# A change to a kernel

A Trainium2 kernel in raw Bass. Each change is traced through the code before it is run; then its result is given, and at the end why.

## The inputs

From the reference program:

~~~python
D_MODEL = 1024
BATCH = 1
SEQ = 512
DEPTH = 2
GRID_W = 64
CTX_LEN = 256
N_MIXERS = 4
HEAD_DIM = 64
ATTN_SCALE = HEAD_DIM ** -0.5
ROPE_THETA = 10000.0
NORM_EPS = 1e-6
Q_BLOCK = 128
N_MOD = 6
DA_HEADS = D_MODEL // (2 * HEAD_DIM)
NA_HEADS = D_MODEL // HEAD_DIM
NA_ROWS_MAX = 8
NA_COLS = 16
LRU_WIDTH = D_MODEL
LRU_BLOCK = 256
LRU_BLOCKS = LRU_WIDTH // LRU_BLOCK
LRU_CONV = 4
LRU_C = 8.0
GQA_Q_HEADS = D_MODEL // HEAD_DIM
GQA_KV_HEADS = GQA_Q_HEADS // 4
D_FF = 4 * D_MODEL
N_META = 16
BLOCK = 128
WINDOW = 128
RET_HEADS = 8
RET_QK_DIM = D_MODEL // 16
RET_V_DIM = D_MODEL // 8
ATT_Q_HEADS = 8
ATT_KV_HEADS = 2
ATT_GROUP = ATT_Q_HEADS // ATT_KV_HEADS
ATT_HEAD_DIM = D_MODEL // 16
ROPE_DIM = ATT_HEAD_DIM // 4
ROPE_THETA_2 = 500000.0
XPOS_THETA = 10000.0
D_FF_2 = 4 * D_MODEL
EPS = 1e-6
NEG_INF = -1e30
RET_QK = RET_HEADS * RET_QK_DIM
RET_V = RET_HEADS * RET_V_DIM
ATT_Q = ATT_Q_HEADS * ATT_HEAD_DIM
ATT_KV = ATT_KV_HEADS * ATT_HEAD_DIM
def setup_inputs(seed=0):
    out = dict(first_inputs(seed))
    for name, value in second_inputs(seed + 1).items():
        if name != "x":
            out[name + "_2"] = value
    return out
def setup_inputs(seed=0):
    import zlib
    import numpy as np
    out = dict(_drawn_inputs(seed))
    spreads = {}
    factors = {'norm1_g': 7.991,
     'a_q_norm_g': 8.0,
     'a_k_norm_g': 8.0,
     'a_lambda_q1': 4.96,
     'a_lambda_k1': 7.683,
     'a_lambda_q2': 4.882,
     'a_lambda_k2': 6.884,
     'a_subln_g': 3.7,
     'b_q_norm_g': 8.0,
     'b_k_norm_g': 8.0,
     'b_rpb': 23.563,
     'norm_mix_post_2': 7.536,
     'norm_ff_pre_2': 2.99,
     'norm_ff_post_2': 9.009,
     'attn_sink_2': 8.0}
    for name, (base, spread) in spreads.items():
        noise = np.random.default_rng([zlib.crc32(name.encode()), seed]).standard_normal(out[name].shape)
        drawn = base * np.exp(spread * noise) if base else spread * noise
        out[name] = jnp.asarray(drawn.astype(out[name].dtype))
    for name, factor in factors.items():
        out[name] = (out[name] * factor).astype(out[name].dtype)
    return out
~~~

## The kernel

This version passes the check below. Parts that the changes do not touch are left out, as marked.

~~~python
# ... lines 1 to 3 stand in the diff
from concourse import mybir
F32 = mybir.dt.float32
F32R = mybir.dt.float32r
ALU = mybir.AluOpType
ACT = mybir.ActivationFunctionType
AX = mybir.AxisListType.X
P = 128
D = 1024
KT = D // P
N_LAT, N_CTX, N_META = 512, 256, 16
N_ALL = N_LAT + N_CTX
N_HYB = N_META + N_LAT
HD = 64
# ... lines 17 to 19 left out
NEG = -1e30
LAM_INIT = 0.8 - 0.6 * float(np.exp(-0.3 * 0))
REL_W = N_LAT + N_HYB
# ... lines 23 to 32 left out
class Line:
    def __init__(self, sem, depth=0):
        self.sem, self.count, self.steps, self.seen, self.depth = sem, 0, [], {}, depth
    def wait(self, *marks):
        for m in marks:
            if m is None:
                continue
            if isinstance(m, list):
                self.wait(*m)
                continue
            sem, value = m
            if self.seen.get(id(sem), 0) < value:
                self.seen[id(sem)] = value
                self.steps.append(lambda e, s=sem, v=value: e.wait_ge(s, v))
    def do(self, emit, *after):
        self.wait(*after)
        if self.depth and self.count >= self.depth:
            self.wait((self.sem, self.count - self.depth + 1))
        self.count += 1
        self.steps.append(lambda e: emit(e).then_inc(self.sem, 1))
        return (self.sem, self.count)
    def group(self, emits, *after):
        self.wait(*after)
        self.steps += emits[:-1]
        return self.do(emits[-1])
    def now(self):
        return (self.sem, self.count)
    def run(self, engine):
        for step in self.steps:
            step(engine)
class Dma:
    def __init__(self, line):
        self.line, self.counts = line, {}
    def load(self, sem, out, in_, *after):
        self.line.wait(*after)
        self.line.steps.append(lambda e: e.dma_start(out, in_).then_inc(sem, 16))
        self.counts[id(sem)] = self.counts.get(id(sem), 0) + 16
# ... lines 70 to 76 stand in the diff
        if n == N_HYB:
            self.spans = [(0, n // 2, 0), (n // 2, n, 512)]
        else:
            self.spans = [(a, min(a + 512, n), a) for a in range(0, n, 512)]
        self.tiles = [(a, min(P, n - a)) for a in range(0, n, P)]
    def psum(self, pair):
        if self.n == N_HYB:
            return pair.rearrange("p (b c) -> p b c", b=2)[:, :, 0:self.n // 2]
        return pair[:, 0:self.n]
    def sbuf(self, ap):
        if self.n == N_HYB:
            return ap.rearrange("p (b c) -> p b c", b=2)
        return ap
def spread(ap, n):
    return bass.AP(ap.tensor, ap.offset, [list(ap.ap[0]), [0, n]])
def program(nc, t, stop=None):
    stack = ExitStack()
    with stack:
        base = nc.sbuf_base + (-nc.sbuf_base) % 64
        limit = nc.sbuf_top
        def sb(name, shape, dt, offset):
            size = int(np.prod(shape[1:])) * 4
# ... lines 99 to 105 stand in the diff
        o_h = o_x + KT * (N_META + N_ALL) * 4
        HB = KT * N_ALL * 4
# ... lines 108 to 110 left out
        o_lcl = o_scr + 6 * N_ALL * 4
# ... lines 112 to 116 left out
        SCR = sb("scratch", [P, 6, N_ALL], F32, o_scr)
        con_at = [o_con]
        def con(name, cols):
            ap = sb(name, [P, cols], F32, con_at[0])
            con_at[0] += -(-cols * 4 // 32) * 32
            return ap
# ... lines 123 to 133 stand in the diff
        LAMN = con("neg_lambda", 1)
        SUBG = con("subln_gain", 1)
# ... lines 136 to 138 left out
        HI_ = con("head_inverse_rms", 2 * 48)
# ... lines 140 to 145 left out
        def vec(name, j=0, n=1):
            return VEC[:, VEC_COLS[name] + j:VEC_COLS[name] + j + n]
        pairs = [Bank(nc.alloc_psum_tensor(f"pair{i}", [P, 1024], F32)[:, :]) for i in range(3)]
        STAT = Bank(nc.alloc_psum_tensor("stat", [P, 512], F32)[:, :])
        OUT = Bank(nc.alloc_psum_tensor("attn_out", [P, 512], F32)[:, :])
        def sem(name):
            return stack.enter_context(nc.semaphore(name))
# ... lines 153 to 158 stand in the diff
            "H_HI": sb("h_hi", [P, KT, N_ALL], F32R, o_h),
            "H_LO": sb("h_lo", [P, KT, N_ALL], F32R, o_h + HB),
            "OT": sb("attn_out_T", [P, KT, N_ALL], F32, o_r),
            "QK": [sb(f"qk{i}", [P, 4, N_ALL], F32, o_r + HB + i * 4 * N_ALL * 4) for i in range(2)],
            "V": [sb(f"v{i}", [P, 6, 256], F32, o_r + HB + 8 * N_ALL * 4 + i * 6 * 256 * 4) for i in range(2)],
            "HID": [sb(f"hidden_{n}", [P, KT, N_ALL], F32R, o_r + i * HB) for i, n in enumerate(("hi", "lo"))],
            "LCL": sb("axial_table", [P, 1024], F32, o_lcl),
# ... lines 166 to 175 stand in the diff
            "RK": sb("ret_k", [P, 2, N_HYB], F32, o_z + 2 * HYB),
            "RV": [sb(f"ret_v{i}", [P, 5, 256], F32, o_z + 4 * HYB + i * 5120) for i in range(2)],
# ... lines 178 to 183 left out
            "AON": sb("win_rows", [P, 5, P], F32, o_z + 6 * HYB + 2560),
# ... lines 185 to 193 left out
        if stop == "MEM":
# ... lines 195 to 201 stand in the diff
            for b in pairs + [STAT, OUT]:
                b.free = []
            def fence():
                marks = [x.now() for x in lines]
                for x in (act, dve, pool):
                    x.wait(*[m for m in marks if m[1] > 0])
# ... lines 208 to 219 left out
            def split_up_to(i):
                while split_done[0] <= i and split_done[0] < len(order):
                    n = split_done[0]
                    split_done[0] += 1
                    issue_up_to(n)
                    if not order[n][1]:
                        continue
                    s = split_no[n] = n_split[0]
                    n_split[0] += 1
                    kt = order[n][0].shape[1] // P
                    r = raw[n % N_RAW][:, 0:kt, :]
                    h, l = whi[s % N_SPLIT][:, 0:kt, :], wlo[s % N_SPLIT][:, 0:kt, :]
                    a = act.do(lambda e: e.activation(h, r, ACT.Copy), raw_mark[n], split_free.get(s - N_SPLIT))
                    d = dve.do(lambda e: e.tensor_tensor(l, r, h.bitcast(F32), ALU.subtract), a)
                    split_mark[s] = [a, d]
                    raw_free[n] = [a, d]
                    issue_up_to(n + N_RAW)
            def weight(src, split=True):
                n = len(used)
# ... lines 239 to 245 stand in the diff
                    return n, raw[n % N_RAW], None, raw_mark[n]
                s = split_no[n]
                return s, whi[s % N_SPLIT], wlo[s % N_SPLIT], split_mark[s]
            def used_raw(n, mark):
                raw_free[n] = [mark]
                issue_up_to(n + N_RAW)
# ... lines 252 to 284 stand in the diff
                def __init__(self, tok):
                    self.tok, self.k, self.pending, self.first = tok, 0, None, True
                def add(self, x, mark):
                    self.flush()
                    j = sq_turn[0] % 2
                    sq_turn[0] += 1
                    sq = SCR[:, 4 + j, 0:self.tok.n]
                    m = act.do(lambda e: e.activation(sq, x, ACT.Square), mark, sq_free[j])
                    self.pending = (sq, j, m)
# ... lines 294 to 330 left out
            def normalise(pair, mark, x_of, gain_of, shift_of, segs, hhi, hlo, hfree=None):
# ... lines 332 to 358 left out
                return marks
            def split_tile(hi, lo, x, *after):
# ... lines 361 to 373 stand in the diff
            def finish_program():
                marks = [x.now() for x in lines]
                m = wdma.load(s_out, t["out"], X[:, :, N_META:N_META + N_LAT], *marks)
                sp.wait(m)
                return used, (pe, act, dve, pool, sp)
            m_in = [aux.load(s_in, SHARED[:, :], t["con_shared"]),
# ... lines 380 to 383 left out
                    aux.load(s_in, X[:, :, N_META + N_LAT:], t["ctx"])][-1]
            m_expo = pool.do(lambda e: e.memset(EXPO[:, :], -0.5))
# ... lines 386 to 393 stand in the diff
            lam = SCR[:, 0, 0:256].rearrange("p (a c) -> p a c", a=4)
# ... lines 395 to 398 left out
            m = dve.do(lambda e: e.tensor_tensor(SMALL[:, 4:5], SMALL[:, 3:4], SMALL[:, 2:3], ALU.subtract), m)
# ... lines 400 to 420 stand in the diff
            def gain_scale(layer, norm, v):
# ... lines 422 to 433 left out
            def x_all(k, n):
                return X[:, k, XM:XM + n]
# ... lines 436 to 443 left out
            def add_residual(layer, v, k, pair, mp, n):
                for a, b, s in segments(n):
                    m = dve.do(lambda e, a=a, b=b, s=s: e.scalar_tensor_tensor(
                        out=x_all(k, n)[:, a:b], in0=pair.view[:, a:b], scalar=mod(layer, v, k, s),
                        in1=x_all(k, n)[:, a:b], op0=ALU.mult, op1=ALU.add), mp, mod_mark[layer], x_read[0])
                pair.free = [m]
                return m
            x_read = [None]
            def project_heads(w, g, qk_buf, v_buf, h_ready, layer, n_q, free):
# ... lines 453 to 468 left out
                def rotate(x, m, kind, hh):
# ... lines 470 to 478 left out
                    marks["r2"] = m4
                    return m4
# ... lines 481 to 487 stand in the diff
                        j = sq_turn[0] % 2
# ... lines 489 to 492 left out
                        pair.free = [msq]
# ... lines 494 to 500 stand in the diff
                        pend.append((rest, (sq, j, msq, m, kind, hh, x)))
# ... lines 502 to 508 stand in the diff
                    pair.free = [m]
                    marks["v"] = m
                    if hh == 0:
                        marks[args[4], args[5]] = f(*args)
                        nq, c48 = len(tok[0].tiles), 48
# ... lines 514 to 524 left out
                        hi = HI_[:, 48 * b:48 * b + 48]
                        m = pool.do(lambda e: e.tensor_tensor(hi, HS[:, 0:48], EXPO[:, 0:48], ALU.pow), m, *free)
                        hs_read[0] = m
# ... lines 528 to 534 stand in the diff
                    for i, (lo, n) in enumerate(Tokens(N_ALL).tiles):
# ... lines 536 to 541 left out
                    m = dve.do(lambda e, x=x, pair=pair: e.tensor_tensor(x, x, pair.view[:, 0:N_ALL], ALU.mult),
# ... lines 543 to 558 stand in the diff
                    hh, qt = units[i]
                    k0 = 0 if qt < 4 else N_LAT
# ... lines 561 to 563 left out
                    ms = []
# ... lines 565 to 575 stand in the diff
                            sm(2 + mp_), sm(mp_), sc[:, mp_:mp_ + 1], -1.0, ALU.mult, ALU.mult), m)
                        pr = SCR[:, mp_, k0:N_ALL]
                        m = act.do(lambda e, pr=pr, pair=pair, mp_=mp_: e.activation(
                            pr, pair.view[:, k0:N_ALL], ACT.Exp, bias=sm(2 + mp_), scale=sc[:, mp_:mp_ + 1],
# ... lines 580 to 585 stand in the diff
                    p0, p1 = SCR[:, 0, k0:N_ALL], SCR[:, 1, k0:N_ALL]
# ... lines 587 to 592 left out
                def values(i, mw):
# ... lines 594 to 601 left out
                    slot["W", i % 2] = m
# ... lines 603 to 612 stand in the diff
                    m = pool.do(lambda e: e.tensor_tensor(sm(11), sm(10), EXPO[:, 0:1], ALU.pow), m)
                    m = dve.do(lambda e: e.tensor_scalar(A["BIAS"][:, 0:P], OUT.view[:, 0:P], sm(11), None, ALU.mult), m)
                    OUT.free = [m]
# ... lines 616 to 628 stand in the diff
                late = None
                for i in range(len(units)):
                    nxt = scores(i + 1) if i + 1 < len(units) else None
                    if late:
# ... lines 633 to 643 stand in the diff
# ... lines 644 to 655 left out
                def scores(i):
# ... lines 657 to 666 left out
# ... lines 667 to 676 stand in the diff
                        out=s_[:, 0:N_LAT], in0=pair.view[:, 0:N_LAT], scalar=sc, in1=bd,
# ... lines 678 to 684 left out
                    m = act.do(lambda e: e.activation(p_, s_[:, :], ACT.Exp, bias=sm(0), accum_out=sm(1)),
# ... lines 686 to 691 stand in the diff
# ... lines 692 to 696 left out
# ... lines 697 to 707 stand in the diff
                    slot["small", i % 2] = m
                    m_on = m
# ... lines 710 to 722 stand in the diff
                late = None
                for i in range(len(units)):
                    nxt = scores(i + 1) if i + 1 < len(units) else None
                    if late:
# ... lines 727 to 764 stand in the diff
                n = tok.n
                for q in range(4):
                    hm = []
                    hfree = pe.now()
                    for m in range(KT):
# ... lines 770 to 776 left out
                        ms = dve.do(lambda e, tmp=tmp, sq=sq: e.tensor_tensor(sq, tmp, tmp, ALU.mult), ma,
# ... lines 778 to 825 left out
            U_HI, U_LO, TAB, TMP, OR, OA, MO = (A[n] for n in ("U_HI", "U_LO", "TAB", "TMP", "OR", "OA", "MO"))
            tok = Tokens(N_HYB)
            row_tiles = [(N_META + P * i, P) for i in range(4)] + [(0, N_META)]
# ... lines 829 to 835 stand in the diff
            def rotate(x, m, perm, cos, sin, j, m_tab):
                pair = take()
                mp = pe.group([lambda e, lo=lo, hi=hi, at=at: e.matmul(pair.view[:, at:at + hi - lo], perm, x[:, lo:hi],
                                                                       start=True, stop=True)
                               for lo, hi, at in tok.spans], m, *pair.free)
                r1, r2 = TMP[:, j, :], TMP[:, 2 + j, :]
                m2 = dve.do(lambda e: e.tensor_tensor(tok.sbuf(r1), tok.psum(pair.view), tok.sbuf(sin), ALU.mult),
                            mp, m_tab, slot.get(("r2", j)))
# ... lines 844 to 847 left out
# ... lines 848 to 854 stand in the diff
# ... lines 855 to 868 left out
            def hybrid_layer(layer, stats, m_tab):
# ... lines 870 to 1018 left out
                def win_values(i, mw):
# ... lines 1020 to 1044 left out
                    m = dve.do(lambda e: e.tensor_scalar(A["AON"][0:nq, qi, HD * sub:HD * sub + HD], OUT.view[0:nq, 0:HD],
                                                         sm2, None, ALU.mult), mp, slot.get(("AON", qi)))
                    OUT.free = [m]
                    slot["small", i % 2] = m
# ... lines 1049 to 1058 stand in the diff
                late = None
                for i in range(len(units)):
                    nxt = win_scores(i + 1) if i + 1 < len(units) else None
# ... lines 1062 to 1068 left out
                for m_ in range(KT):
# ... lines 1070 to 1074 left out
                    mb = dve.do(lambda e, s1=s1, pair=pair: e.tensor_tensor(tok.sbuf(s1), tok.psum(pair.view),
# ... lines 1076 to 1085 left out
                for m_ in range(KT):
# ... lines 1087 to 1089 left out
                    for s_, gate, wo, xh, xl, kt, rdy in (
# ... lines 1091 to 1097 left out
                        mb = dve.do(lambda e, s_=s_, pair=pair: e.tensor_tensor(tok.sbuf(s_), tok.psum(pair.view),
# ... lines 1099 to 1143 left out
        order, _ = emit_all([], stop)
        _, (pe, act, dve, pool, sp) = emit_all(list(order), stop)
# ... lines 1146 to 1161 left out
def tiles_of(w):
    k, n = w.shape
    kt = min(k // P, KT)
    w = w.reshape(k // (kt * P), kt, P, n // P, P).transpose(0, 3, 2, 1, 4)
    return np.ascontiguousarray(w.reshape(-1, P, kt * P))
# ... lines 1167 to 1176 left out
    return np.ascontiguousarray(np.concatenate(parts, axis=1))
def shape_constants():
# ... lines 1179 to 1185 left out
    axial = swap(i ^ 1)
    xpos = swap(np.where(d < 32, i + 32, i - 32))
    rope = swap(np.where(d < 8, i + 8, np.where(d < 16, i - 8, i)))
    col = np.arange(GRID_W)
    start = np.clip(col - 8, 0, GRID_W - 16)
    inside = (col[None, :] >= start[:, None]) & (col[None, :] < start[:, None] + 16)
    inside = np.tile(inside, (2, 1)).astype(f)
    j = np.arange(3 * P)[None, :]
    near = np.where(np.abs(j - P - i[:, None]) <= P, 0.0, NEG).astype(f)
    meta_q = 112 + np.arange(P)[:, None]
# ... lines 1196 to 1203 stand in the diff
    ang = ang[:, d // 2].T.astype(f)
# ... lines 1205 to 1208 left out
    xc, xs = np.cos(ang), np.sin(ang) * np.where(d < 32, -1, 1)[:, None]
    fr = (f(500000.0) ** (-np.arange(0, 16, 2, dtype=f) / f(16))).astype(f)
    ang = fr[d % 8][:, None] * pos[None, :]
    turned = (d < 16)[:, None]
# ... lines 1213 to 1219 stand in the diff
    out = shape_constants()
# ... lines 1221 to 1223 left out
    rows = lambda x: np.ascontiguousarray(x.reshape(-1, KT, P).transpose(2, 1, 0))
    out["x"], out["ctx"], out["meta"] = rows(a["x"][0]), rows(a["ctx"][0]), rows(a["meta_tokens_2"])
    flat = np.concatenate([np.zeros(P, np.float32), a["b_rpb"].reshape(-1), np.zeros(P, np.float32)])
# ... lines 1227 to 1233 stand in the diff
        out[f"w_mlp2_{i}"] = tiles_of(a["w_mlp2"][i])
# ... lines 1235 to 1258 left out
~~~

## The check

Each version is built for the chip and then run in the instruction-level simulator with its race detector on. The run must end, and the outputs must be finite and agree with the reference within bounds. A version can fail by a data race, a semaphore race, a deadlock, NaN or inf, wrong values, a read of memory that it has not written, or a refusal by the build. The simulator fills memory that was never written with NaN and refuses most reads of bytes that still belong to an earlier tile. The race detector takes semaphore waits and drains, with what follows from them, as order. Queue order serves between TensorE's matmuls and transposes, except in the row-tile case below; on another engine it does not order a compute instruction's write after an earlier compute instruction's read, whatever the distance. It also counts as data races, when nothing orders them, two engines on one PSUM bank and 32-partition quadrant, reads included; two matmuls from different row tiles of one tiling mode into one bank and quadrant; and two Pool instructions in which different Q7 cores both read or both write the same 16 partitions, the cores being counted from each operand's start partition. A wait on an engine's compute instruction covers its earlier compute instructions. Most reads of SBUF or PSUM bytes last written under another tensor's name are refused, padding included.

## Change 1, to the kernel above

~~~diff
--- before.py
+++ after.py
@@ -1,3 +1,4 @@
+import itertools
 from contextlib import ExitStack
 import numpy as np
 import concourse.bass as bass
@@ -70,7 +71,13 @@
         return (sem, self.counts[id(sem)])
 class Bank:
     def __init__(self, view):
-        self.view, self.free = view, []
+        self.view, self.open, self._free = view, False, []
+    @property
+    def free(self):
+        return self._free
+    @free.setter
+    def free(self, marks):
+        self._free, self.open = marks, False
 class Tokens:
     def __init__(self, n):
         self.n = n
@@ -99,7 +106,7 @@
             assert base + offset + size <= limit, (name, base + offset + size - limit)
             return nc.alloc_sbuf_tensor_at(name, shape, dt, offset=base + offset)
         CH = KT * P * 4
-        N_RAW, N_SPLIT = 3, 3
+        N_RAW, N_SPLIT, LOOK = 3, 3, 1
         o_raw, o_whi = 0, N_RAW * CH
         o_wlo = o_whi + N_SPLIT * CH
         o_x = o_wlo + N_SPLIT * CH
@@ -123,11 +130,11 @@
         SHARED = con("shape_constants", t["con_shared"].shape[1])
         VEC = con("vectors", N_VEC)
         ident, perm_axial = SHARED[:, 0:128], SHARED[:, 128:256]
-        perm_xpos, perm_rope = SHARED[:, 256:384], SHARED[:, 384:512]
-        col_in, col_out = SHARED[:, 512:576], SHARED[:, 576:640]
-        near, near_meta = SHARED[:, 640:1024], SHARED[0:N_META, 1024:1152]
-        ones, pair_ones = SHARED[:, 1152:1153], SHARED[:, 1153:1155]
-        CS = con("c_silu", 16)
+        col_in, col_out = SHARED[:, 256:320], SHARED[:, 320:384]
+        near = SHARED[:, 384:768]
+        ones, pair_ones, quarters = SHARED[:, 768:769], SHARED[:, 769:771], SHARED[:, 771:773]
+        CS = con("c_silu", 8 * 32)
+        ROWS = con("mod_rows", P)
         MOD = [con(f"mod{i}", 96) for i in range(2)]
         GS = con("gain_scale", 16)
         LOGD = con("log_decay", 32)
@@ -153,6 +160,7 @@
         s_raw = [sem(f"s_raw{i}") for i in range(N_RAW)]
         s_in, s_tab, s_band, s_out = sem("s_in"), sem("s_tab"), sem("s_band"), sem("s_out")
         sems = {n: sem("s_" + n) for n in ("pe", "act", "dve", "pool", "sp")}
+        bias_at = con_at[0]
         HYB = N_HYB * 4
         o_z = o_r + (KT + 4) * HYB
         A = {
@@ -166,10 +174,12 @@
             "SCR2": sb("rotate_scratch", [P, 1024], F32, o_lcl + 4096),
             "BAND": [sb(f"band{i}", [P, 14, 64], F32, o_lcl + i * 14 * 64 * 4) for i in range(2)],
             "BIAS": con("bias_rows", RPB_W),
+            "PADN": sb("query_padded_n", [P, 2, P], F32, o_lcl + 2 * 14 * 64 * 4),
             "WT": con("weights_T", N_ALL),
+            "PADQ": sb("query_padded", [P, 2, P], F32, bias_at + P * 4),
             "U_HI": sb("u_hi", [P, KT, N_HYB], F32R, o_h),
             "U_LO": sb("u_lo", [P, KT, N_HYB], F32R, o_h + KT * HYB),
-            "TAB": sb("hybrid_tables", [P, 4 * N_HYB + REL_W], F32, o_h + 2 * KT * HYB),
+            "TAB": sb("hybrid_tables", [P, 4 * N_HYB + REL_W + 3 * P], F32, o_h + 2 * KT * HYB),
             "OR": sb("retention_out_T", [P, KT, N_HYB], F32, o_r),
             "OA": sb("window_out_T", [P, 4, N_HYB], F32, o_r + KT * HYB),
             "RQ": sb("ret_q", [P, 2, N_HYB], F32, o_z),
@@ -195,7 +205,8 @@
             print("left", limit - base - con_at[0])
         def emit_all(order, stop):
             pe, sp = Line(sems["pe"]), Line(sems["sp"])
-            act, dve, pool = (Line(sems[n], depth=2) for n in ("act", "dve", "pool"))
+            act, dve = (Line(sems[n], depth=2) for n in ("act", "dve"))
+            pool = Line(sems["pool"], depth=1)
             lines = [pe, act, dve, pool]
             wdma, aux = Dma(sp), Dma(pool)
             used = []
@@ -239,7 +250,11 @@
                 used.append((src, split))
                 if n >= len(order):
                     order.append((src, split))
-                split_up_to(n + 1)
+                ahead, i = LOOK, n
+                while ahead and i + 1 < len(order) and i + 1 < n + N_RAW:
+                    i += 1
+                    ahead -= order[i][1]
+                split_up_to(i)
                 kt = src.shape[1] // P
                 if not split:
                     issue_up_to(n)
@@ -252,33 +267,73 @@
             turn = [0]
             def take():
                 turn[0] += 1
+                while pairs[turn[0] % 3].open:
+                    turn[0] += 1
+                pairs[turn[0] % 3].open = True
                 return pairs[turn[0] % 3]
-            def product_T(w, xhi, xlo, tok, *after, kt=KT):
+            COL = 1 / 2400
+            def drain(pieces):
+                while True:
+                    try:
+                        next(pieces)
+                    except StopIteration as end:
+                        return end.value
+            def pieces_T(w, xhi, xlo, tok, *after, kt=KT, cols=None, last=True, k0=0):
+                s, h, l, ready = w
+                if cols is not None:
+                    n_c = KT * P // kt
+                    h, l = (x[:, :, :].rearrange("p k c -> p (k c)").rearrange("p (k c) -> p k c", c=n_c)[:, :, cols]
+                            for x in (h, l))
+                pair = take()
+                pe.wait(ready, *pair.free, *after)
+                for k in range(kt):
+                    mm = []
+                    for i, (a, b) in enumerate(((h, xhi), (h, xlo), (l, xhi))):
+                        for lo, hi, at in tok.spans:
+                            mm.append(lambda e, k=k, a=a, b=b, lo=lo, hi=hi, at=at, i=i: e.matmul(
+                                pair.view[:, at:at + hi - lo], a[:, k, :], b[:, k0 + k, lo:hi],
+                                start=(k == 0 and i == 0), stop=(k == kt - 1 and i == 2)))
+                    if k < kt - 1:
+                        pe.steps += mm
+                        if k % 2:
+                            yield 6 * tok.n * COL
+                    else:
+                        m = pe.group(mm)
+                if last:
+                    split_free[s] = m
+                yield 6 * tok.n * COL
+                return pair, m
+            def pieces_N(w, xhi, xlo, tiles, *after):
                 s, h, l, ready = w
                 pair = take()
-                mm = []
-                for k in range(kt):
-                    for a, b in ((h, xhi), (h, xlo), (l, xhi)):
-                        for lo, hi, at in tok.spans:
-                            mm.append(lambda e, k=k, a=a, b=b, lo=lo, hi=hi, at=at: e.matmul(
-                                pair.view[:, at:at + hi - lo], a[:, k, :], b[:, k, lo:hi],
-                                start=(k == 0 and a is h and b is xhi), stop=(k == kt - 1 and a is l)))
-                m = pe.group(mm, ready, *pair.free, *after)
-                split_free[s] = m
+                pe.wait(ready, *pair.free, *after)
+                for t_, (lo, n, at) in enumerate(tiles):
+                    mm = []
+                    for k in range(KT):
+                        for i, (a, b) in enumerate(((h, xhi), (h, xlo), (l, xhi))):
+                            mm.append(lambda e, k=k, a=a, b=b, i=i, lo=lo, n=n, at=at: e.matmul(
+                                pair.view[0:n, at:at + P], b[:, k, lo:lo + n], a[:, k, :],
+                                start=(k == 0 and i == 0), stop=(k == KT - 1 and i == 2)))
+                    if t_ < len(tiles) - 1:
+                        pe.steps += mm
+                    else:
+                        split_free[s] = m = pe.group(mm)
+                    yield 24 * 2 * P * COL
                 return pair, m
-            def product_N(w, xhi, xlo, tiles, *after):
-                s, h, l, ready = w
-                pair = take()
-                mm = []
-                for lo, n, at in tiles:
-                    for k in range(KT):
-                        for a, b in ((h, xhi), (h, xlo), (l, xhi)):
-                            mm.append(lambda e, k=k, a=a, b=b, lo=lo, n=n, at=at: e.matmul(
-                                pair.view[0:n, at:at + P], b[:, k, lo:lo + n], a[:, k, :],
-                                start=(k == 0 and a is h and b is xhi), stop=(k == KT - 1 and a is l)))
-                m = pe.group(mm, ready, *pair.free, *after)
-                split_free[s] = m
-                return pair, m
+            def product_T(*a, **k):
+                return drain(pieces_T(*a, **k))
+            class Fill:
+                def __init__(self, *pieces):
+                    self.pieces = [iter(p) for p in pieces]
+                def __call__(self, us):
+                    while us > 0 and self.pieces:
+                        cost = next(self.pieces[0], None)
+                        if cost is None:
+                            self.pieces.pop(0)
+                        else:
+                            us -= cost
+                def rest(self):
+                    self(1e9)
             sq_free = [None, None]
             sq_turn = [0]
             class RowStats:
@@ -361,13 +416,6 @@
                 a = act.do(lambda e: e.activation(hi, x, ACT.Copy), *after)
                 d = dve.do(lambda e: e.tensor_tensor(lo, x, hi.bitcast(F32), ALU.subtract), a)
                 return [a, d]
-            def interleave(main, side, every=1):
-                side = iter(side)
-                for i, _ in enumerate(main):
-                    if i % every == every - 1:
-                        next(side, None)
-                for _ in side:
-                    pass
             def run(pieces):
                 for _ in pieces:
                     pass
@@ -386,8 +434,9 @@
             dve.do(lambda e: e.memset(RS[:, :], 1.0))
             m_mv = dve.do(lambda e: e.memset(MV[:, :], 1.0))
             dve.do(lambda e: e.memset(HS[:, :], 1.0))
-            cs = CS[:, :].rearrange("p (k s) -> p k s", s=2)
-            m_cs = [act.do(lambda e, s=s, v=v: e.activation(cs[:, :, s], vec(v, 0, 8), ACT.Silu), m_in)
+            csp = CS[:, :].rearrange("p (k s) -> p k s", s=32)
+            m = dve.do(lambda e: e.memset(CS[:, :], 0.0))
+            m_cs = [act.do(lambda e, s=s, v=v: e.activation(csp[:, :, s], vec(v, 0, 8), ACT.Silu), m_in, m)
                     for s, v in enumerate(("c", "c_ctx"))][-1]
             m = act.do(lambda e: e.activation(LOGD[:, :], vec("decay", 0, 32), ACT.Exp), m_in)
             m_logd = dve.do(lambda e: e.tensor_scalar(LOGD[:, :], LOGD[:, :], -1.0, None, ALU.mult), m)
@@ -400,21 +449,28 @@
             m_lam = dve.do(lambda e: e.tensor_scalar(LAMN[:, :], SMALL[:, 4:5], LAM_INIT, None, ALU.subtract), m)
             m_subg = dve.do(lambda e: e.tensor_scalar(SUBG[:, :], vec("subln"), 1.0 - LAM_INIT, None, ALU.mult))
             mod_mark = {}
+            slot = {}
             def modulation(layer, m_from, m_to):
                 for m in range(m_from, m_to):
                     n, w, _, ready = weight(t[f"w_mod{layer}"][m], split=False)
                     pair = take()
-                    mm = [lambda e, k=k, w=w, pair=pair: e.matmul(pair.view[:, 0:2], w[:, k, :], cs[:, k, :],
-                                                                  start=(k == 0), stop=(k == KT - 1))
-                          for k in range(KT)]
+                    mm = [lambda e, k=k, w=w, pair=pair: e.matmul(
+                        pair.view[32 * (k % 4):32 * (k % 4) + 32, 0:P], csp[:, k, :], w[:, k, :],
+                        start=(k < 4), stop=(k >= 4)) for k in range(KT)]
                     mp = pe.group(mm, ready, m_cs, *pair.free)
                     used_raw(n, mp)
+                    mc = act.do(lambda e, pair=pair: e.activation(ROWS[:, :], pair.view[:, 0:P], ACT.Copy), mp,
+                                slot.get("rows"))
+                    yield 0.7
+                    mp = pe.group([lambda e, pair=pair: e.matmul(pair.view[:, 512:514], ROWS[:, :], quarters,
+                                                                 start=True, stop=True)], mc)
+                    slot["rows"] = mp
                     md = dve.do(lambda e, m=m, pair=pair: e.tensor_scalar(
-                        MOD[layer][:, 2 * m:2 * m + 2], pair.view[:, 0:2], vec("b_mod", 48 * layer + m), None,
+                        MOD[layer][:, 2 * m:2 * m + 2], pair.view[:, 512:514], vec("b_mod", 48 * layer + m), None,
                         ALU.add), mp)
                     pair.free = [md]
                     mod_mark[layer] = md
-                    yield
+                    yield 0.2
             def mod(layer, v, k, s):
                 j = 2 * (KT * v + k) + s
                 return MOD[layer][:, j:j + 1]
@@ -481,7 +537,8 @@
                 for hh in range(2):
                     for kind in range(2):
                         x = qk_buf[b][:, 2 * kind + hh, 0:tok[kind].n]
-                        pair, mp = product_T(weight(w[8 * kind + 2 * g + hh]), H_HI, H_LO, tok[kind], *h_ready)
+                        pair, mp = yield from pieces_T(weight(w[8 * kind + 2 * g + hh]), H_HI, H_LO, tok[kind],
+                                                       *h_ready)
                         n = tok[kind].n
                         m = act.do(lambda e, x=x, pair=pair, n=n, kind=kind: e.activation(
                             x, pair.view[:, 0:n], ACT.Copy, scale=vec(gains[kind])), mp, *free)
@@ -494,7 +551,7 @@
                         if pend:
                             f, args = pend.pop()
                             marks[args[4], args[5]] = f(*args)
-                        yield
+                            yield 1.5
                         def rest(sq, j, msq, m, kind, hh, x):
                             head_stats(sq, j, msq, kind, hh)
                             return rotate(x, m, kind, hh) if rope else m
@@ -502,7 +559,7 @@
                 f, args = pend.pop()
                 for hh in range(2):
                     tiles = [(lo, n, lo) for lo, n in Tokens(N_ALL).tiles]
-                    pair, mp = product_N(weight(w[16 + 2 * g + hh]), H_HI, H_LO, tiles, *h_ready)
+                    pair, mp = yield from pieces_N(weight(w[16 + 2 * g + hh]), H_HI, H_LO, tiles, *h_ready)
                     m = act.do(lambda e, hh=hh, pair=pair: e.activation(
                         v_buf[b][:, :, P * hh:P * hh + P], pair.view[:, 0:N_ALL].rearrange("p (j c) -> p j c", c=P),
                         ACT.Copy), mp, *free)
@@ -528,7 +585,7 @@
                         m_hi = m
                         m_hq = dve.do(lambda e: e.tensor_scalar(HQ[:, 48 * b:48 * b + 48], hi, SCALE, None,
                                                                 ALU.mult), m, *free)
-                    yield
+                        yield 1.5
                 for hh in range(2):
                     pair = take()
                     mm = []
@@ -543,16 +600,17 @@
                                mp, marks[1, hh])
                     pair.free = [m]
                     marks[1, hh] = m
+                    yield 2.0
                 ready[g] = list({id(v): v for v in (marks[0, 0], marks[0, 1], marks[1, 0], marks[1, 1],
                                                     marks["v"], m_hq)}.values())
-                yield
-            hs_read = [None]
+            hs_read, m_padq = [None], [None]
+            FILL = 1.25
+            PADQ, PADN = A["PADQ"], A["PADN"]
             ready = {}
             SQH = SCR[:, 4:6, :]
-            slot = {}
             def after_of(name):
                 return slot.get(name)
-            def diff_units(g):
+            def diff_units(g, fill):
                 b = g % 2
                 units = [(hh, qt) for hh in range(2) for qt in range(6)]
                 def scores(i):
@@ -565,11 +623,13 @@
                     for mp_ in range(2):
                         r = slice(HD * mp_, HD * mp_ + HD)
                         pair = take()
-                        q = A["QK"][b][r, hh, P * qt:P * qt + P]
-                        mm = [lambda e, a=a, c=c, q=q, r=r, pair=pair: e.matmul(
-                            pair.view[:, a:c], q, A["QK"][b][r, 2 + hh, a:c], start=True, stop=True)
+                        q = PADQ[:, mp_, :]
+                        mq = pool.do(lambda e, q=q, r=r: e.tensor_copy(q[r], A["QK"][b][r, hh, P * qt:P * qt + P]),
+                                     *ready[g], slot.get(("padq", mp_)), m_padq[0])
+                        mm = [lambda e, a=a, c=c, q=q, pair=pair: e.matmul(
+                            pair.view[:, a:c], q, A["QK"][b][:, 2 + hh, a:c], start=True, stop=True)
                             for a, c in ((0, N_LAT), (N_LAT, N_ALL)) if a >= k0]
-                        m = pe.group(mm, *ready[g], *pair.free)
+                        m = slot["padq", mp_] = pe.group(mm, mq, *pair.free)
                         m = dve.do(lambda e, pair=pair, mp_=mp_: e.tensor_reduce(
                             sm(mp_), pair.view[:, k0:N_ALL], AX, ALU.max), m, after_of(("small", i % 2)))
                         m = dve.do(lambda e, mp_=mp_: e.tensor_scalar(
@@ -580,6 +640,7 @@
                             accum_out=sm(4 + mp_)), m, after_of(("P", mp_)))
                         pair.free = [m]
                         ms.append(m)
+                        fill(FILL)
                     m = dve.do(lambda e: e.reciprocal(SMALL[:, base_ + 6:base_ + 8], SMALL[:, base_ + 4:base_ + 6]), *ms)
                     m2 = dve.do(lambda e: e.tensor_scalar(sm(8), sm(7), LAMN[:, 0:1], None, ALU.mult), m, m_lam)
                     w = SCR[:, 2 + i % 2, k0:N_ALL]
@@ -603,10 +664,12 @@
                     a, c = P * kts[0], N_ALL
                     m = act.do(lambda e: e.activation(A["WT"][:, a:c], pair.view[:, a:c], ACT.Copy), m, after_of("WT"))
                     pair.free = [m]
+                    fill(FILL)
                     m = pe.group([lambda e, k=k: e.matmul(
                         OUT.view[:, 0:P], A["WT"][:, P * k:P * k + P], A["V"][b][:, k, P * hh:P * hh + P],
                         start=(k == kts[0]), stop=(k == 5)) for k in kts], m, *OUT.free)
                     slot["WT"] = m
+                    fill(FILL)
                     m = act.do(lambda e: e.activation(A["BIAS"][:, 0:P], OUT.view[:, 0:P], ACT.Square,
                                                       accum_out=sm(9)), m, after_of("ON"))
                     m = dve.do(lambda e: e.tensor_scalar(sm(10), sm(9), 1.0 / P, EPS, ALU.mult, ALU.add), m)
@@ -616,13 +679,13 @@
                     slot["small", i % 2] = m
                     m_on = m
                     def turn_over():
-                        m = pe.group([lambda e: e.transpose(STAT.view[:, 256:256 + P], A["BIAS"][:, 0:P], ident)],
-                                     m_on, *STAT.free)
+                        m = pe.group([lambda e: e.transpose(OUT.view[:, 256:256 + P], A["BIAS"][:, 0:P], ident)],
+                                     m_on, *OUT.free)
                         slot["ON"] = m
                         k = 2 * g + hh
-                        m = act.do(lambda e: e.activation(OT[:, k, P * qt:P * qt + P], STAT.view[:, 256:256 + P],
+                        m = act.do(lambda e: e.activation(OT[:, k, P * qt:P * qt + P], OUT.view[:, 256:256 + P],
                                                           ACT.Copy, scale=SUBG[:, 0:1]), m, m_subg)
-                        STAT.free = [m]
+                        OUT.free = [m]
                         ot_mark[k] = m
                     return turn_over
                 mw = scores(0)
@@ -633,11 +696,10 @@
                         late()
                     late = values(i, mw)
                     mw = nxt
-                    yield
                 late()
                 group_done[g] = [x.now() for x in lines]
             ot_mark, group_done = {}, {}
-            def near_units(g):
+            def near_units(g, fill):
                 b = g % 2
                 units = [(tt, qt, sub) for tt in range(2) for sub in range(2) for qt in range(4)]
                 band_mark = {}
@@ -667,10 +729,12 @@
                     base_ = 16 * (i % 2)
                     sm = lambda j: SMALL[:, base_ + j:base_ + j + 1]
                     pair = take()
-                    q = A["QK"][b][r, tt, P * qt:P * qt + P]
-                    m = pe.group([lambda e, a=a, c_=c_: e.matmul(
-                        pair.view[:, a:c_], q, A["QK"][b][r, 2 + tt, a:c_], start=True, stop=True)
-                        for a, c_ in ((0, N_LAT), (N_LAT, N_ALL))], *ready[g], *pair.free)
+                    q = PADN[:, sub, :]
+                    mq = pool.do(lambda e: e.tensor_copy(q[r], A["QK"][b][r, tt, P * qt:P * qt + P]),
+                                 *ready[g], slot.get(("padq", sub)), m_padq[0])
+                    m = slot["padq", sub] = pe.group([lambda e, a=a, c_=c_: e.matmul(
+                        pair.view[:, a:c_], q, A["QK"][b][:, 2 + tt, a:c_], start=True, stop=True)
+                        for a, c_ in ((0, N_LAT), (N_LAT, N_ALL))], mq, *pair.free)
                     s_ = SCR[:, i % 2, :]
                     f = [after_of(("S", i % 2)), after_of(("small", i % 2))]
                     m = dve.do(lambda e: e.scalar_tensor_tensor(
@@ -686,6 +750,7 @@
                                m, after_of(("W", i % 2)))
                     slot["S", i % 2] = m
                     m2 = dve.do(lambda e: e.reciprocal(sm(2), sm(1)), m)
+                    fill(FILL)
                     return [m, m2]
                 def values(i, mw):
                     tt, qt, sub = units[i]
@@ -697,11 +762,13 @@
                     slot["W", i % 2] = m
                     m = act.do(lambda e: e.activation(A["WT"][:, :], pair.view[:, 0:N_ALL], ACT.Copy), m, after_of("WT"))
                     pair.free = [m]
+                    fill(FILL)
                     v0 = P * tt + HD * sub
                     m = pe.group([lambda e, k=k: e.matmul(
                         OUT.view[:, 0:HD], A["WT"][:, P * k:P * k + P], A["V"][b][:, k, v0:v0 + HD],
                         start=(k == 0), stop=(k == 5)) for k in range(6)], m, *OUT.free)
                     slot["WT"] = m
+                    fill(FILL)
                     m = dve.do(lambda e: e.tensor_scalar(OT[:, qt, N_LAT + HD * sub:N_LAT + HD * sub + HD], OUT.view[:, 0:HD],
                                                          sm, None, ALU.mult), m, *mw, after_of(("ON4", qt)))
                     OUT.free = [m]
@@ -710,13 +777,13 @@
                     if sub == 0:
                         return None
                     def turn_over():
-                        m = pe.group([lambda e: e.transpose(STAT.view[:, 256:256 + P], OT[:, qt, N_LAT:N_LAT + P], ident)],
-                                     m_on, *STAT.free)
+                        m = pe.group([lambda e: e.transpose(OUT.view[:, 256:256 + P], OT[:, qt, N_LAT:N_LAT + P], ident)],
+                                     m_on, *OUT.free)
                         slot["ON4", qt] = m
                         k = 2 * g + tt
-                        m = act.do(lambda e: e.activation(OT[:, k, P * qt:P * qt + P], STAT.view[:, 256:256 + P],
+                        m = act.do(lambda e: e.activation(OT[:, k, P * qt:P * qt + P], OUT.view[:, 256:256 + P],
                                                           ACT.Copy), m)
-                        STAT.free = [m]
+                        OUT.free = [m]
                         ot_mark[k] = m
                     return turn_over
                 mw = scores(0)
@@ -727,38 +794,51 @@
                         late()
                     late = values(i, mw)
                     mw = nxt
-                    yield
                 if late:
                     late()
                 group_done[g] = [x.now() for x in lines]
             def attention_layer(layer, units, h_ready, side):
                 w = t["a_w_qkv"] if layer == 0 else t["b_w_qkv"]
+                wo6, wo2 = (t["a_w_o6"], t["a_w_o2"]) if layer == 0 else (t["b_w_o6"], t["b_w_o2"])
                 n_q = N_ALL if layer == 0 else N_LAT
+                tok = Tokens(n_q)
+                pad = PADQ if layer == 0 else PADN
+                m_padq[0] = pool.do(lambda e: e.memset(pad[:, :, :], 0.0))
                 run(project_heads(w, 0, A["QK"], A["V"], h_ready, layer, n_q, []))
+                mh = []
+                def output_part():
+                    done = pe.now()
+                    for k in range(6):
+                        mh.extend(split_tile(H_HI[:, k, 0:n_q], H_LO[:, k, 0:n_q], OT[:, k, 0:n_q], ot_mark[k], done))
+                        yield 0.3
+                    for m in range(KT):
+                        pair, mp = yield from pieces_T(weight(wo6[m]), H_HI, H_LO, tok, *mh, kt=6)
+                        add_residual(layer, 2, m, pair, mp, n_q)
                 side = iter(side)
                 for g in range(4):
-                    nxt = iter(()) if g == 3 else project_heads(
-                        w, g + 1, A["QK"], A["V"], h_ready, layer, n_q, group_done.get(g - 1, []))
-                    step = 2
-                    for i, _ in enumerate(units(g)):
-                        if i % step == 1:
-                            next(nxt, None)
-                        next(side, None)
-                    for _ in nxt:
-                        pass
-                for _ in side:
-                    pass
+                    if g < 3:
+                        fill = Fill(project_heads(w, g + 1, A["QK"], A["V"], h_ready, layer, n_q,
+                                                  group_done.get(g - 1, [])),
+                                    itertools.islice(side, 22))
+                    else:
+                        for _ in side:
+                            pass
+                        fill = Fill(output_part())
+                    units(g, fill)
+                    fill.rest()
                 mh = []
-                done = pe.now()
-                for k in range(KT):
-                    mh += split_tile(H_HI[:, k, 0:n_q], H_LO[:, k, 0:n_q], OT[:, k, 0:n_q], ot_mark[k], done)
-                stats = RowStats(Tokens(n_q))
-                w = t["a_w_o"] if layer == 0 else t["b_w_o"]
+                for k in range(6, KT):
+                    mh += split_tile(H_HI[:, k, 0:n_q], H_LO[:, k, 0:n_q], OT[:, k, 0:n_q], ot_mark[k])
+                stats = RowStats(tok)
                 fence()
-                for m in range(KT):
-                    pair, mp = product_T(weight(w[m]), H_HI, H_LO, Tokens(n_q), *mh)
-                    mx = add_residual(layer, 2, m, pair, mp, n_q)
-                    stats.add(x_all(m, n_q), mx)
+                for half in range(2):
+                    w_ = weight(wo2[half])
+                    for j in range(4):
+                        m = 4 * half + j
+                        pair, mp = product_T(w_, H_HI, H_LO, tok, *mh, kt=2, cols=slice(P * j, P * j + P),
+                                             last=(j == 3), k0=6)
+                        mx = add_residual(layer, 2, m, pair, mp, n_q)
+                        stats.add(x_all(m, n_q), mx)
                 return stats
             def mlp(xhi, xlo, hid, tok, w1, w2, h_ready, finish_tile, side=()):
                 side = iter(side)
@@ -829,7 +909,10 @@
             x_of = lambda k: X[:, k, 0:N_HYB]
             m_tab = aux.load(s_tab, TAB[:, :], t["con_hybrid"])
             tab = lambda j: TAB[:, N_HYB * j:N_HYB * (j + 1)]
-            rel = TAB[:, 4 * N_HYB:]
+            rel = TAB[:, 4 * N_HYB:4 * N_HYB + REL_W]
+            perm_xpos, perm_rope, near_meta = (TAB[:, 4 * N_HYB + REL_W + P * i:4 * N_HYB + REL_W + P * (i + 1)]
+                                               for i in range(3))
+            near_meta = near_meta[0:N_META]
             stats = RowStats(tok)
             for k in range(KT):
                 stats.add(x_of(k), None)
@@ -848,7 +931,7 @@
                 return m4
             def rows_N(w, v, cols, h_ready, free):
                 tiles = [(lo, P, P * i) for i, (lo, _) in enumerate(row_tiles)]
-                pair, mp = product_N(w, U_HI, U_LO, tiles, *h_ready)
+                pair, mp = drain(pieces_N(w, U_HI, U_LO, tiles, *h_ready))
                 m = act.do(lambda e: e.activation(v[:, 0:4, cols], pair.view[:, 0:512].rearrange(
                     "p (j c) -> p j c", c=P), ACT.Copy), mp, *free)
                 m = act.do(lambda e: e.activation(v[0:N_META, 4, cols], pair.view[0:N_META, 512:640], ACT.Copy))
@@ -1049,10 +1132,10 @@
                     if sub == 0:
                         return None
                     def turn_over():
-                        mt = pe.group([lambda e: e.transpose(STAT.view[:, 256:256 + nq], A["AON"][0:nq, qi, :],
-                                                             ident[0:nq, 0:nq])], m, *STAT.free)
+                        mt = pe.group([lambda e: e.transpose(OUT.view[:, 256:256 + nq], A["AON"][0:nq, qi, :],
+                                                             ident[0:nq, 0:nq])], m, *OUT.free)
                         slot["AON", qi] = mt
-                        STAT.free = [act.do(lambda e: e.activation(OA[:, pr, q0:q0 + nq], STAT.view[:, 256:256 + nq],
+                        OUT.free = [act.do(lambda e: e.activation(OA[:, pr, q0:q0 + nq], OUT.view[:, 256:256 + nq],
                                                                    ACT.Copy), mt)]
                     return turn_over
                 mw = win_scores(0)
@@ -1196,8 +1279,9 @@
     near_meta = np.where(128 + i[None, :] - meta_q <= P, 0.0, NEG).astype(f)
     ones = np.ones((P, 1), f)
     pair_ones = (i[:, None] // HD == np.arange(2)[None, :]).astype(f)
-    shared = np.concatenate([np.eye(P, dtype=f), axial, xpos, rope, inside, (1 - inside) * f(NEG), near, near_meta,
-                             ones, pair_ones], axis=1).astype(f)
+    quarters = (i[:, None] % 32 == np.arange(2)[None, :]).astype(f)
+    shared = np.concatenate([np.eye(P, dtype=f), axial, inside, (1 - inside) * f(NEG), near,
+                             ones, pair_ones, quarters], axis=1).astype(f)
     tok = np.arange(N_LAT)
     inv = (f(10000.0) ** (-np.arange(16, dtype=f) / f(16))).astype(f)
     ang = np.concatenate([(tok // GRID_W).astype(f)[:, None] * inv, (tok % GRID_W).astype(f)[:, None] * inv], axis=1)
@@ -1213,7 +1297,7 @@
     rc = np.where(turned, np.cos(ang), 1.0)
     rs = np.where(turned, np.sin(ang) * np.where(d < 8, -1, 1)[:, None], 0.0)
     rel = np.arange(REL_W)[None, :] - N_LAT - i[:, None]
-    con_hybrid = np.concatenate([xc, xs, rc, rs, rel], axis=1).astype(f)
+    con_hybrid = np.concatenate([xc, xs, rc, rs, rel, xpos, rope, near_meta], axis=1).astype(f)
     return {"con_shared": shared, "con_axial": np.ascontiguousarray(con_axial),
             "con_hybrid": np.ascontiguousarray(con_hybrid)}
 def layout(a):
@@ -1227,7 +1311,11 @@
     start = P + 15 * 31 * np.arange(16)[:, None] + (31 + 15 - 31 * (np.arange(P) // 64) - np.arange(P) % 64)[None, :]
     out["rpb"] = np.stack([np.stack([flat[i:i + RPB_W] for i in row]) for row in start])
     out["a_w_qkv"], out["b_w_qkv"] = tiles_of(a["a_w_qkv"][0]), tiles_of(a["b_w_qkv"][0])
-    out["a_w_o"], out["b_w_o"] = tiles_of(a["a_w_o"][0]), tiles_of(a["b_w_o"][0])
+    for n in "ab":
+        wo = a[f"{n}_w_o"][0]
+        out[f"{n}_w_o6"] = tiles_of(wo[:6 * P])
+        out[f"{n}_w_o2"] = np.ascontiguousarray(
+            wo[6 * P:].reshape(2, P, 2, 4 * P).transpose(2, 1, 0, 3).reshape(2, P, KT * P))
     for i in range(2):
         out[f"w_mod{i}"] = tiles_of(a["w_mod"][i])
         out[f"w_mlp1_{i}"] = tiles_of(a["w_mlp1"][i])
~~~

### Trace

**Step 1, the hunks in order.**
- `Bank` gains `open`. `take()` skips open pairs, and the `free` setter closes them.
- `LOOK = 1` sets the look-ahead in `weight`. `pool` goes to depth 1.
- SHARED loses perm_xpos, perm_rope and near_meta and gains `quarters`. CS grows to 256 columns, and ROWS is new.
- PADQ lies in BIAS's bytes and PADN behind BAND. TAB grows by 3·P columns.
- Products become the generators `pieces_T` and `pieces_N`, driven by `Fill`. `interleave` is removed.
- `modulation` uses four column tiles, then a `quarters` matmul.
- `project_heads` yields costs. The score matmuls read zero-padded queries copied by Pool.
- Turn-over transposes move from STAT to OUT.
- The output projection is split into w_o6 and w_o2.
- In the hybrid part perm_xpos, perm_rope and near_meta become views of TAB.
- Host arrays follow these changes.

**Step 2, space and indices.** SHARED goes from 1155 columns (4620 B, padded to 4640) to 773 (3092 B, padded to 3104), a saving of 1536. CS adds 960 and ROWS adds 512. The net is −64 B. The host order is eye 0:128, axial :256, inside :320, outside :384, near :768, ones 768, pair_ones 769:771, quarters 771:773, which matches the slices. TAB takes 4·528 + 1040 + 384 = 3536 columns, 14144 B, starting 33792 B after o_h, so it ends at 47936. Two HB blocks are 49152, so it stays below o_r.

**Step 3, PADQ and PADN.** PADQ starts 512 B after bias_at and ends at 1536. Layer 0 uses only `A["BIAS"][:, 0:P]`, bytes 0:512. RPB_W stands in left-out lines, but BAND's 14 × 64 shape with a row step of 31 suggests at least 384 columns. PADN occupies 7168 to 8192 of o_lcl, behind the two BANDs and over SCR2's tail. It is memset in layer 1, after layer 0's `fence()` made Pool wait for every compute line. Layer 1 does not use PADQ, so the BIAS load over it is never read under the wrong name.

**Step 4, padded queries.** For mp_=0 Pool copies partitions 0:64 into PADQ[:, 0] after `ready[g]`, the previous reader `slot["padq", 0]` and `m_padq[0]`. PE waits for `mq`. Partitions 64:128 keep the memset zeros, so the K=128 product equals the old K=64 one. For mp_=1 the halves swap. Both Pool operands start on the same partition, and depth 1 makes each Pool instruction wait for its predecessor. The QK buffer is rewritten after `group_done[g-1]`, whose marks include Pool's. This is ordered.

**Step 5, modulation.** For k=0..3 the outputs go to quadrants 0..3 with start, and k=4..7 add to the same quadrants. The Trainium skill's PSUM page says `first_mm` clears bank × written quadrants, so no quadrant loses another's sum. All rows are used (K=128), so only the column tiles differ. ACT copies 128 partitions, all written because csp is memset to 32 columns. The second matmul writes column 512, in the pair's other bank, and sums rows with i % 32 = s. ROWS is guarded by `slot["rows"]`. `quarters` is covered because `m_cs` follows `m_in`. Values agree.

**Step 6, open pairs.** Can `take()` spin for ever? A suspended `pieces_T` or modulation holds one pair, and a unit holds one more. In `scores`, `pair.free = [m]` stands before `fill(FILL)`, and likewise in `values`. `Fill` runs only its first generator. At most two of three are open in the printed attention code. Some users of `take()` are left out.

**Step 7, weights.** `split_up_to(i)` stops at n+2 at most, whose raw slot was last used by n−1. Only one split is taken ahead, so `split_free` of s−3 is already recorded. Each weight is fetched when its product starts, and no second weight stream runs inside it. The emission passes choose the same order. Every printed wait refers to a mark emitted earlier, so no cycle appears.

**Step 8, OUT.** The transpose waits for `m_on` and `*OUT.free`; ACT's copy becomes OUT.free, and the next value matmul waits for it. During `fill` between the value matmul and its reader, the printed filler uses pairs and STAT, not OUT. The bank is ordered.

**Step 9, output projection.** With g=3, tiles 0..5 of OT are complete from groups 0..2. `done = pe.now()` is evaluated after group 2's `fill.rest()`, so all H readers are covered. ACT's wait on it also precedes the splits of k=6,7, and DVE follows ACT through `a`. For w_o6, kt is 6. For w_o2, n_c = 1024 // 2 = 512; half 1, j=3 gives output tile 7, and `k0=6` picks inputs 6 and 7. The host transpose gives [half, p, k, 512]. The side is drained before `mod(layer, 2, ...)` is read. Twenty-two yields are eleven whole modulations. This closes on the printed lines.

**Step 10, the moved permutations.** Who orders PE's read of perm_xpos after its load? The write is `m_tab = aux.load(s_tab, TAB[:, :], t["con_hybrid"])`. Previously the bytes came with `m_in`, which PE had long since covered. The read is in the hybrid `rotate`: `pe.group([... e.matmul(pair.view[...], perm, x[:, lo:hi] ...)], m, *pair.free)`. Its waits are the producer of x and the pair's last reader; `m_tab` is not among them. It appears one instruction later, on DVE: `mp, m_tab, slot.get(("r2", j))`. That wait follows the matmul and cannot order it.

**Step 11, does another chain cover it?** The DMA is issued on Pool's queue, but issue is not completion. The Trainium skill's DMA page says the data has landed only once the full semaphore increment has arrived. `Line.now()` marks and `fence()` contain only compute semaphores, never s_tab. `stats.add(x_of(k), None)` and the projections read X, U and weights, not TAB. So at the first rotation neither x's producer nor pair.free shows a wait on s_tab. Later rotations are covered through DVE's r2 and pair.free. The start of `hybrid_layer` is left out and might use `rel` with m_tab before the first rotate; the printed lines show no such wait.

**Step 12, other moves.** near_meta is read from TAB in the window part, after the rotations made DVE wait for m_tab. The removed `interleave` has no printed caller; the left-out lines do not show one.

**Step 13, weighing.** The fault met first is the unordered pair of accesses on TAB: the s_tab DMA write against PE's stationary read of perm_xpos or perm_rope. The load has time to finish before the read, so values would probably be right, but the detector counts order, not time. Doubt remains only over an early m_tab wait in unseen lines. The forecast is a data race.

Verdict before the run: it fails with a data race (chance of passing: 29 in 100).

### Result

The version failed with a data race.

~~~text
RaceCondition: Single-core race (core 0)
READ(hybrid_tables_99) without proper synchronization with prior op WRITE(hybrid_tables_99) that updates s_tab to 32, but this READ only waited on s_tab >= 16. The prior op is SDMA packets on SWDGE queue 0 (qPoolDynamic) engines 0,1,2,3,4,5,6,7,8,9,10,11,12,13,14,15 (#23 on engine 0).
Prior Instruction I-44712 :  PL DMACopy wait:S[s_dve]>=1583 out=[dt.float32@hybrid_tables_99_set:[[3536, 128], [1, 3536]]] in=[dt.float32@in_con_hybrid_set:[[3536, 128], [1, 3536]]] queue=qPoolDynamic mode=Copy oob_is_err=True cce_op=AluOpType.bypass single_packet=False ant_dge_precooked=False  update:S[s_tab]+=16
Current Instruction I-13582 :  PE Matmult out=[dt.float32@pair1_set:[[1024, 128], [1, 264]]] in=[dt.float32@ret_q_102_set:[[1056, 128], [1, 264]], dt.float32@hybrid_tables_99_set+3152:[[3536, 128], [1, 128]]] start_tensor_calc=True stop_tensor_calc=True tile_size=(128, 128) tile_position=(0, 0) 
Prior Instruction Traceback:
  File
~~~

## Trying a fix

Step 10 found this fault. Offset 3152 is 4 · 528 + 1040, the start of perm_xpos in TAB. PE's matmul with `ret_q_102` reads it knowing only s_tab >= 16, while the con_hybrid load raises s_tab to 32. The hybrid `rotate` must wait for `m_tab` on PE.

~~~diff
--- before.py
+++ after.py
@@ -921,5 +921,5 @@
                 mp = pe.group([lambda e, lo=lo, hi=hi, at=at: e.matmul(pair.view[:, at:at + hi - lo], perm, x[:, lo:hi],
                                                                        start=True, stop=True)
-                               for lo, hi, at in tok.spans], m, *pair.free)
+                               for lo, hi, at in tok.spans], m, m_tab, *pair.free)
                 r1, r2 = TMP[:, j, :], TMP[:, 2 + j, :]
                 m2 = dve.do(lambda e: e.tensor_tensor(tok.sbuf(r1), tok.psum(pair.view), tok.sbuf(sin), ALU.mult),
~~~

PE now waits for s_tab >= 32 before the first matmul on perm_xpos, and the same line serves perm_rope. The load is issued on Pool before any rotation and waits for nothing later, so no cycle forms, and no bytes move. The reader of near_meta is left out; it likely follows a wait on `m_tab`. The risk left is a second fault later in the hybrid part, such as in the OUT transposes, that the first one hid. Chance of passing: 82 in 100.

The patched version passed the check.

The run confirms that PE's wait on `m_tab` orders the matmul after the load; the patched version was not run on a chip. The patch cures the fault: it adds only the missing order of a rotation's matmul after the load, and every part of the change stays. The forecast guessed at the left-out reader of near_meta, and the pass reports no fault there. No other printed place needs the same mend.

## Why change 1 failed

The deciding rule comes from the Trainium skill's DMA page: the data has landed only once the full completion increment has arrived. Here the reader on PE therefore needs that increment in its own order, before its read.

Before the change the permutations lay in SHARED, loaded with `m_in`, and the printed read of TAB in `rotate`, that of `sin` on DVE, was guarded by `m_tab`. A chip has the same unguarded read. Bytes left there from before the load could be read in place of the permutation, though perhaps rarely, because the load is issued early; not run.

The trace in hindsight. The forecast was right. Steps 10 and 11 decided it: the read of TAB on PE, the wait on DVE one instruction later, and no s_tab mark in `now()` or `fence()`.

The sums of step 2 recount: −64 B, 3536 columns, 14144 B, ending at 47936.

Step 3 guessed the width of BIAS, and steps 6 and 12 rested partly on left-out lines. Step 11's "Later rotations are covered" was not shown, since `take()` may return a pair that no rotation has used yet.

The result settles the open doubt about an early `m_tab` wait in `hybrid_layer`: nothing unseen ordered this matmul. The patched version's pass supports the closings on padded queries, OUT and the split projection under the checker, though no run tested those hunks alone.

To carry over. When a constant moves from one loaded buffer to another, find every engine that reads it and check that each read is ordered after the new load's full increment, for example by the engine's own wait on the DMA mark or through a chain of waits that contains it. A wait on the next engine's instruction does not order the read before it.
